# A change to a kernel

A Trainium2 kernel in raw Bass. Each change is traced through the code before it is run; then its result is given, and at the end why.

## The inputs

From the reference program:

~~~python
D_MODEL = 2048
BATCH = 1
SEQ = 256
DEPTH = 1
D_POOL = D_MODEL // 2
POOL_WINDOWS = (2, 4, 8, 16)
POOL_GROUPS = len(POOL_WINDOWS)
POOL_GW = D_POOL // POOL_GROUPS
D_HGRN = D_MODEL // 2
HGRN_HEAD_DIM = 128
HGRN_HEADS = D_HGRN // HGRN_HEAD_DIM
CHUNK = 64
D_IN = D_POOL + 4 * D_HGRN + 2 * D_MODEL
D_FF = ((8 * D_MODEL // 3 + 127) // 128) * 128
CONV_WIDTH = 3
PLE_DIM = 256
EPS = 1e-6
kernel_name = "hybrid_pool_hgrn2_gated_block"
_drawn_inputs = setup_inputs
def setup_inputs(seed: int = 0) -> dict:
    key = jax.random.key(seed)
    ks = jax.random.split(key, 24)
    f32 = jnp.float32
    def nrm(k, shape, scale):
        return jax.random.normal(k, shape, f32) * scale
    L = DEPTH
    return {
        "x": nrm(ks[0], (BATCH, SEQ, D_MODEL), 1.0),
        "p": nrm(ks[1], (DEPTH, BATCH, SEQ, PLE_DIM), 1.0),
        "ln_mix_w": 1.0 + nrm(ks[2], (L, D_MODEL), 0.02),
        "w_in": nrm(ks[3], (L, D_MODEL, D_IN), D_MODEL ** -0.5),
        "pool_mix_w": nrm(ks[4], (L, POOL_GROUPS, POOL_GW, POOL_GW), POOL_GW ** -0.5),
        "pool_scale": 1.0 + nrm(ks[5], (L, D_POOL), 0.02),
        "hgrn_lb_logits": nrm(ks[6], (DEPTH + 1, D_HGRN), 0.1),
        "hgrn_norm_w": 1.0 + nrm(ks[7], (L, D_HGRN), 0.02),
        "w_branch_a": nrm(ks[8], (L, D_POOL, D_MODEL), D_POOL ** -0.5),
        "w_branch_b": nrm(ks[9], (L, D_HGRN, D_MODEL), D_HGRN ** -0.5),
        "w_out": nrm(ks[10], (L, D_MODEL, D_MODEL), D_MODEL ** -0.5),
        "ln_ffn_w": 1.0 + nrm(ks[11], (L, D_MODEL), 0.02),
        "w_up": nrm(ks[12], (L, D_MODEL, 2 * D_FF), D_MODEL ** -0.5),
        "conv_w": nrm(ks[13], (L, CONV_WIDTH, 2 * D_FF), CONV_WIDTH ** -0.5),
        "conv_b": nrm(ks[14], (L, 2 * D_FF), 0.01),
        "w_down": nrm(ks[15], (L, D_FF, D_MODEL), D_FF ** -0.5),
        "ln_ple_w": 1.0 + nrm(ks[16], (L, D_MODEL), 0.02),
        "w_ple_gate": nrm(ks[17], (L, D_MODEL, D_MODEL), D_MODEL ** -0.5),
        "w_ple": nrm(ks[18], (L, PLE_DIM, D_MODEL), PLE_DIM ** -0.5),
        "ln_final_w": 1.0 + nrm(ks[19], (D_MODEL,), 0.02),
    }
def setup_inputs(seed=0):
    import zlib
    import numpy as np
    out = dict(_drawn_inputs(seed))
    spreads = {}
    factors = {'ln_mix_w': 3.473,
     'pool_scale': 59.1,
     'hgrn_norm_w': 78.232,
     'ln_ffn_w': 14.316,
     'conv_b': 27.988,
     'ln_ple_w': 200.0,
     'ln_final_w': 24.504,
     'w_ple_gate': 22.832,
     'p': 8.0,
     'w_ple': 8.0}
    for name, (base, spread) in spreads.items():
        noise = np.random.default_rng([zlib.crc32(name.encode()), seed]).standard_normal(out[name].shape)
        drawn = base * np.exp(spread * noise) if base else spread * noise
        out[name] = __import__('jax').numpy.asarray(drawn.astype(out[name].dtype))
    for name, factor in factors.items():
        out[name] = (out[name] * factor).astype(out[name].dtype)
    return out
~~~

## The kernel

This version passes the check below. Parts that the changes do not touch are left out, as marked.

~~~python
from contextlib import ExitStack
import concourse.bass as bass
import numpy as np
from concourse import mybir
ALU = mybir.AluOpType
ACT = mybir.ActivationFunctionType
AX_X = mybir.AxisListType.X
F32 = mybir.dt.float32
F32R = mybir.dt.float32r
I32 = mybir.dt.int32
P = 128
SEQ = 256
TB = SEQ // P
D = 2048
KD = D // P
D_POOL = 1024
D_HGRN = 1024
WINDOWS = (2, 4, 8, 16)
GW = D_POOL // len(WINDOWS)
HEADS = 8
CHUNK = 64
D_IN = D_POOL + 4 * D_HGRN + 2 * D
D_FF = ((8 * D // 3 + 127) // 128) * 128
KF = D_FF // P
PLE = 256
EPS = 1e-6
NCOL = 512
NQ = D // NCOL
FW = NCOL // 2
LAST_FW = D_FF % FW
HALVES = (64, 32, 16, 8, 4, 2, 1)
LN_MIN = 2.0 ** -64
RING = 4
LEAD = RING - 1
UK = KD // 2
UB = D_POOL // P // 2
UD = (KF + 1) // 2
NUP = (D_FF + FW - 1) // FW
MIX = 10 * UK
WOUT = MIX + NQ * 2 * (UK + UB)
UP = WOUT + NQ * UK
DOWN = UP + NUP * UK
GATE = DOWN + NQ * UD
UNITS = GATE + NQ * (UK + 1)
C_MIX = 10
C_WOUT = C_MIX + 4 * NQ
C_UP = C_WOUT + NQ
C_DOWN = C_UP + NUP
C_GATE = C_DOWN + NQ
COL_Q, COL_F, COL_I, COL_G = (D_POOL + j * D_HGRN for j in range(4))
COL_GA = D_POOL + 4 * D_HGRN
COL_GB = COL_GA + D
PROJ = [c + NCOL * g for g in range(2) for c in (COL_Q, COL_F, COL_I, COL_G)] + [0, NCOL]
END = [UK * (c + 1) for c in range(10)]
LEVEL0 = [END[4 * g + 1] + 5 + 2 * g for g in range(2)]
PV = [LEVEL0[g] + 26 for g in range(2)]
OBT = [PV[g] + 4 + 2 * g for g in range(2)]
def level_slot(g, l):
    return LEVEL0[g] + 3 * (l - 1)
def merge_slot(n, k):
    return MIX + n * 2 * (UK + UB) + (2 * UK - 1 if n and k == 0 else UK, 2 * UK, 2 * UK + UB, 2 * (UK + UB))[k]
def gate_unit(n, i, a=0):
    return MIX + n * 2 * (UK + UB) + 2 * i + a
OUT_ORDER = ([(i, a) for a in range(2) for i in range(2)] + [(i, a) for i in range(2, UK - 2) for a in range(2)]
             + [(i, a) for a in range(2) for i in range(UK - 2, UK)])
def out_unit(p, i, a=0):
    return WOUT + 2 * UK * p + OUT_ORDER.index((i, a))
def out_slot(n):
    return WOUT + 2 * UK * (n // 2) + 2 * UK - 2 + 2 * (n % 2)
X1_LAG = (2, 2, 1, 2)
def up_slot(j):
    return UP + UK * (j + 1)
def down_slot(n):
# ... lines 74 to 80 stand in the diff
N_OUTS = sum(map(len, OUT_AT))
SEVENS = ([gate_unit(n, i) for n in range(1, NQ) for i in GATES_AT] + [out_unit(p, i) for p in range(2) for i in OUT_AT[p]]
          + [down_unit(p, i) for p in range(2) for i in SEVEN_AT[p]])
SEVEN = {u: q for q, u in enumerate(SEVENS)}
OUT_FORMS = [2, 4, 3]
DOWN_FORMS = len(GATES_AT) + len(OUT_FORMS)
FORM = ([f for n in range(1, NQ) for f in range(len(GATES_AT))] + [len(GATES_AT) + OUT_FORMS.index(i) for p in range(2) for i in OUT_AT[p]]
        + [DOWN_FORMS + q for q in range(len(SEVENS) - N_GATES - N_OUTS)])
N_FORMS = FORM[-1] + 1
SUMS_AT = {MIX + 2 * UK - 5 + 3 * f: f for f in range(len(GATES_AT))}
SUMS_AT.update((WOUT + at, len(GATES_AT) + f) for f, at in enumerate([-12, -9, 12]))
SUMS_AT.update((max(u - 4, DOWN + UK), FORM[q]) for u, q in SEVEN.items() if u >= DOWN)
FIRST_FORM_AT = min(s for s in SUMS_AT if s >= DOWN)
# ... lines 94 to 100 stand in the diff
    return GATE + (UK + 1) * n + UK
def ple_slot(n):
    return gate_slot(n) + 1
def chunk_end(c):
    if c < C_MIX:
        return END[c]
    if c < C_WOUT:
        return merge_slot((c - C_MIX) // 4, (c - C_MIX) % 4)
    if c < C_UP:
        return out_slot(c - C_WOUT)
    if c < C_DOWN:
        return up_slot(c - C_UP)
    if c < C_GATE:
        return down_slot(c - C_DOWN)
    return (gate_slot, ple_slot)[(c - C_GATE) % 2]((c - C_GATE) // 2)
P_T = GATE + 4
X_TOK_AT = [gate_unit(NQ - 1, UK) + 2 * n + 4 for n in range(NQ)]
MIX_LAG = 7
PAD = max(WINDOWS)
SQ_AT = 6
MS_AT = SQ_AT + 4
STORE0 = MS_AT + 3
AUX_USES = sorted(
    [(MS_AT, "ms"), (STORE0 + 1, "qT0"), (END[4] + 2, "qT1")]
    + [(END[4 * g + 1] + 1, f"fT{g}") for g in range(2)]
    + [(LEVEL0[g] + 1, f"diag{g}") for g in range(2)]
    + [(level_slot(g, l) + 3, f"prod{g}.{l}") for g in range(2) for l in range(1, 9)]
    + [(PV[g], f"pv{g}") for g in range(2)]
    + [(OBT[g], f"obT{g}") for g in range(2)]
    + [(END[8 + g] + 1 + MIX_LAG * k, f"{('uT', 'mix')[k]}{g}") for g in range(2) for k in range(2)]
    + [(out_slot(n) + X1_LAG[n], f"x1T{n}") for n in range(NQ)]
    + [(UP + 5, "rB")]
)
AUX = {name: a for a, (_, name) in enumerate(AUX_USES)}
AUX_AT = {}
for _slot, _name in AUX_USES:
    AUX_AT.setdefault(_slot, []).append(_name)
assert len(AUX) == len(AUX_USES)
VECS = [("ln_mix", KD), ("ln_ffn", KD), ("ln_ple", KD), ("pool_scale", 8), ("hgrn_norm", 8), ("lb", 16)]
VCOL = {}
_n = 0
for _name, _rows in VECS:
    VCOL[_name] = _n
    _n += _rows
NVEC = _n
UP_PAIRS = (NUP - 2) // 2
X2_AT = {down_slot(n) + 2: n for n in range(NQ)}
MT_AT = {merge_slot(n, 3) + 2: n for n in range(NQ)}
GATES_COMBINE_AT = [gate_unit(n, GATES_AT[-1]) + 5 for n in range(NQ)]
OUT_COMBINE_AT = [out_unit(p, OUT_AT[p][-1]) + 5 for p in range(2)]
COMBINE_AT = [down_slot(2 * p) - 4 for p in range(2)]
SPLIT_TB = 3
def up_tile(j):
    return max(2 * j - 1, 0)
FILL = 312
def plus(base, per, it):
    return base if it is None else it * per + base
def build(nc, x, x_t, p_t, vecs, convs, w_in, pool_mix_w, w_branch_a, w_branch_b, w_out, w_up, w_down,
          w_ple_gate, w_ple, ln_final_w, ident_c, levels_c, counts_c, out):
    with ExitStack() as ctx:
        def sem(name):
            return ctx.enter_context(nc.semaphore(name))
        def sb(name, shape, dt=F32, where=ctx):
            return where.enter_context(nc.sbuf_tensor(name, shape, dt))
        ident = sb("ident", [P, P])
        vecT = sb("vecT", [P, NVEC])
        convT = sb("convT", [P, 4, 2 * KF])
        lbT = sb("lbT", [P, 2, HEADS])
        ssq = sb("ssq", [P, 4, TB, NQ])
# ... lines 170 to 183 left out
        xT = sb("xT", [P, KD, 2, SEQ], F32R)
        xT_hi, xT_lo = xT[:, :, 0, :], xT[:, :, 1, :]
        raw = sb("raw", [P, RING, 2, NCOL])
        w_hi = sb("w_hi", [P, RING, 2, NCOL], F32R)
        w_lo = sb("w_lo", [P, RING, 2, NCOL], F32R)
        early = ExitStack()
        x_all = sb("x_all", [P, KD + KD * SEQ], F32, early)
        ln_mix, x_raw = x_all[:, 0:KD], x_all[:, KD:].rearrange("p (k t) -> p k t", t=SEQ)
        early.close()
        mixer = ExitStack()
        yaT_hi = sb("yaT_hi", [P, 8, SEQ], F32R, mixer)
        yaT_lo = sb("yaT_lo", [P, 8, SEQ], F32R, mixer)
        obT_hi = sb("obT_hi", [P, 8, SEQ], F32R, mixer)
        obT_lo = sb("obT_lo", [P, 8, SEQ], F32R, mixer)
        pooling = ExitStack()
        wT = sb("wT", [P, 4, PAD + SEQ], F32, pooling)
        pooling.close()
        sig_a = sb("sig_a", [P, TB, NCOL], F32, mixer)
        sig_b = sb("sig_b", [P, TB, NCOL], F32, mixer)
        hg = ExitStack()
        tok = sb("tok", [P, TB, NCOL], F32, hg)
        qT = sb("qT", [P, 4, SEQ], F32, hg)
        kT = sb("kT", [P, 4, SEQ], F32, hg)
        bT = sb("bT", [P, 4, SEQ], F32, hg)
        dec = sb("dec", [P, 2, 4 * SEQ], F32, hg)
        scT = sb("scT", [P, 8, P], F32, hg)
        scX = sb("scX", [P, 4, P], F32, hg)
        v_tok = sb("v_tok", [P, TB, NCOL], F32, hg)
        g_tok = sb("g_tok", [P, TB, NCOL], F32, hg)
        scan_keep = sb("scan_keep", [P, P], F32, hg)
        levels = sb("levels", [P, len(HALVES), 2, P // 2], F32, hg)
        dT = sb("dT", [P, 4, SEQ], F32, hg)
        counts = sb("counts", [P, 4, PAD], F32, hg)
        uT = sb("uT", [P, 2, 4, PAD + SEQ], F32, hg)
        mixw = sb("mixw", [P, 4, 2, GW], F32, hg)
        hg.close()
        mg = ExitStack()
        mT_hi = sb("mT_hi", [P, KD, SEQ], F32R, mg)
        mT_lo = sb("mT_lo", [P, KD, SEQ], F32R, mg)
        m_tok = sb("m_tok", [P, TB, NCOL], F32, mg)
        mg.close()
        mixer.close()
        ffn = ExitStack()
        aT_hi = sb("aT_hi", [P, KF, SEQ], F32R, ffn)
        aT_lo = sb("aT_lo", [P, KF, SEQ], F32R, ffn)
        up_tmp = ExitStack()
        z = sb("z", [P, 4, SEQ], F32, up_tmp)
        cv = sb("cv", [P, 4, SEQ], F32, up_tmp)
        act_sig = sb("act_sig", [P, 2, SEQ], F32, up_tmp)
        act = sb("act", [P, 2, SEQ], F32, up_tmp)
        rB = sb("rB", [P, SEQ], F32, up_tmp)
        up_tmp.close()
        w_sums = sb("w_sums", [P, 4, NCOL], F32, ffn)
        a_sums = sb("a_sums", [P, 2, SEQ], F32, ffn)
        a_sums_hi = sb("a_sums_hi", [P, 2, 4, P], F32R, ffn)
        a_sums_lo = sb("a_sums_lo", [P, 2, 4, P], F32R, ffn)
        ffn.close()
        w_sums_hi, w_sums_lo = (xT[:, KD // 2 + 4 * k:KD // 2 + 4 * (k + 1), :, :].rearrange("p k h t -> p (k h t)")
                                .rearrange("p (a n) -> p a n", n=NCOL) for k in range(2))
        last = ExitStack()
        lnf = sb("lnf", [P, D], F32, last)
        sig_g = sb("sig_g", [P, TB, NCOL], F32, last)
        p_raw = sb("p_raw", [P, 2, SEQ], F32, last)
        pT_hi = sb("pT_hi", [P, 2, SEQ], F32R, last)
        pT_lo = sb("pT_lo", [P, 2, SEQ], F32R, last)
        last.close()
        main = ctx.enter_context(nc.psum_tensor("main", [P, 2, TB, NCOL], F32))
        aux = ctx.enter_context(nc.psum_tensor("aux", [P, 2, 2 * NCOL], F32))
        raw_full = [sem(f"raw_full{r}") for r in range(RING)]
        hi_full = sem("hi_full")
        lo_full = sem("lo_full")
        hi_negated, lo_added = sem("hi_negated"), sem("lo_added")
        units_done = sem("units_done")
        aux_ready = sem("aux_ready")
        x_in = [sem(f"x_in{i}") for i in range(UK)]
        raw_half = [sem(f"raw_half{r}") for r in range(RING)]
        junk_set, first_hi, hi_half, lo_half = map(sem, ("junk_set", "first_hi", "hi_half", "lo_half"))
        sq_part, sum_part = sem("sq_part"), sem("sum_part")
        const_in, vec_in, conv_in, tok_in, late_in, p_in, lnf_in, out_done = map(
            sem, ("const_in", "vec_in", "conv_in", "tok_in", "late_in", "p_in", "lnf_in", "out_done"))
        lb_ready, scan_keep_set, half_set = map(sem, ("lb_ready", "scan_keep_set", "half_set"))
        xT_hi_ready, xT_ready = map(sem, ("xT_hi_ready", "xT_ready"))
        tok_ready = sem("tok_ready")
        qT_ready, sig_f, gate_lin, gate_f, log_f, b_ready = map(
            sem, ("qT_ready", "sig_f", "gate_lin", "gate_f", "log_f", "b_ready"))
        arg_ready, dec_ready, qk_ready = map(sem, ("arg_ready", "dec_ready", "qk_ready"))
        arg_part = sem("arg_part")
        sc_zero, sc_ready, scX_ready = map(sem, ("sc_zero", "sc_ready", "scX_ready"))
        v_ready, g_sig, g_ready = map(sem, ("v_ready", "g_sig", "g_ready"))
        o_ready, o_sq, o_sum, o_ms, o_root, o_rstd, o_gated, o_normed = map(
            sem, ("o_ready", "o_sq", "o_sum", "o_ms", "o_root", "o_rstd", "o_gated", "o_normed"))
        obT_hi_ready, obT_ready = map(sem, ("obT_hi_ready", "obT_ready"))
        pad_set, uT_ready, sums_ready, means_ready, dT_ready, yaT_hi_ready, yaT_ready = map(
            sem, ("pad_set", "uT_ready", "sums_ready", "means_ready", "dT_ready", "yaT_hi_ready", "yaT_ready"))
        gates_ready, gated, m_ready, mT_hi_ready, mT_ready = map(
            sem, ("gates_ready", "gated", "m_ready", "mT_hi_ready", "mT_ready"))
        x_new, sq_ready, ms_sum, ms_ready, root_ready, rstd_ready = map(
            sem, ("x_new", "sq_ready", "ms_sum", "ms_ready", "root_ready", "rstd_ready"))
        z_half, z_read, z_ready, conv0, conv1, conv2, sig_u, prod_u, act_ready, aT_hi_ready, aT_ready = map(
            sem, ("z_half", "z_read", "z_ready", "conv0", "conv1", "conv2", "sig_u", "prod_u", "act_ready", "aT_hi_ready", "aT_ready"))
        pT_hi_ready, pT_ready, sig_ready, emb_ready, y_pre = map(
            sem, ("pT_hi_ready", "pT_ready", "sig_ready", "emb_ready", "y_pre"))
        w_diffs, w_summed, w_sums_hi_ready, w_sums_ready, w_sums_done = map(
            sem, ("w_diffs", "w_summed", "w_sums_hi_ready", "w_sums_ready", "w_sums_done"))
        a_joined, a_sum_part, a_summed, a_sums_hi_ready, a_sums_ready = map(
            sem, ("a_joined", "a_sum_part", "a_summed", "a_sums_hi_ready", "a_sums_ready"))
        x2_turned, copied, combined = map(sem, ("x2_turned", "copied", "combined"))
        m_turned, gate_sums = sem("m_turned"), sem("gate_sums")
        gate_done, ple_done, end_sq, base_sum, base_ready, end_ms, end_root, end_rstd = map(
            sem, ("gate_done", "ple_done", "end_sq", "base_sum", "base_ready", "end_ms", "end_root", "end_rstd"))
        y_low, y_high = sem("y_low"), sem("y_high")
        newton = sem("newton")
        def row_tiles(w):
            return w[0].rearrange("(k p) n -> p k n", p=P)
        w_in_v, w_a_v, w_b_v, w_out_v = map(row_tiles, (w_in, w_branch_a, w_branch_b, w_out))
        w_up_v, w_down_v, w_pg_v, w_ple_v = map(row_tiles, (w_up, w_down, w_ple_gate, w_ple))
        def aux_flat(name):
            return aux[:, AUX[name] % 2, :]
        def aux_blocks(name, n=4):
            return aux[:, AUX[name] % 2, 0:n * SEQ].rearrange("p (b t) -> p b t", t=SEQ)
        def aux_arrived(eng, name, it=None):
            eng.wait_ge(aux_ready, plus(AUX[name] + 1, 2, it))
        def lo_arrived(eng, u, it=None):
            if it is None and u in LO_BY_DMA:
                eng.wait_ge(lo_added, 16 * (LO_BY_DMA.index(u) + 1))
            else:
                eng.wait_ge(lo_full, plus(lo_split(u), 2 * UK, it))
        def chunk_done(eng, c, it=None):
            eng.wait_ge(units_done, plus(chunk_end(c), 2 * UK, it))
        def main_acc(c, tb, width=NCOL):
            if C_MIX <= c < C_WOUT and (c - C_MIX) % 4 >= 2:
                return aux[:, 1 - (c - C_MIX) % 2, tb * NCOL:tb * NCOL + width]
            return main[:, c % 2, tb, 0:width]
        def gate_product(k):
            return aux[:, 1 - k % 2, (k // 2) * NCOL:(k // 2 + 1) * NCOL]
        def m_blocks():
            return aux[:, 0, :].rearrange("p (b t) -> p b t", t=SEQ)
        def sums_parts(q):
            if q < N_GATES:
                return gate_sums_hi, gate_sums_lo
            return w_sums_hi, w_sums_lo
        def form_place(f):
            return 2 if f == 2 else f % 2
        def form_parts(f):
            if f == 2:
                return [t[:, KD - 4:KD - 2, :].rearrange("p k (h t) -> p (k h) t", t=P) for t in (mT_hi, mT_lo)]
            return a_sums_hi[:, f % 2], a_sums_lo[:, f % 2]
        def form_before(f):
            return max(e for e in range(f) if form_place(e) == form_place(f))
        def down_acc(n, tb):
            return main[:, n, tb, :] if n < 2 else aux[:, n - 2, tb * NCOL:(tb + 1) * NCOL]
        def product(p, k):
            return main[:, k // 2, k % 2, :] if p else aux[:, k // 2, (k % 2) * NCOL:(k % 2 + 1) * NCOL]
        def x2_blocks(n):
            flat = main[:, n, :, :].rearrange("p b n -> p (b n)") if n < 2 else aux[:, n - 2, :]
            return flat.rearrange("p (b t) -> p b t", t=SEQ)
        def last_ple(b):
            return main[:, (C_GATE + 1) % 2, 1 - b, 0:FW]
        def up_acc(j, b=slice(0, 4)):
            banks = aux[:].rearrange("p a (b n) -> p (a b) n", n=NCOL) if j % 2 else main[:].rearrange("p a b n -> p (a b) n")
            return banks[:, b, :]
        def width_of(u, it):
            return 2 * LAST_FW if it is None and UP <= u < UP + UK else NCOL
        def cols(n):
            return slice(n * NCOL, (n + 1) * NCOL)
        def in_time(tb):
            return slice(2 * P - 1, P - 1, -1) if tb else slice(0, P)
        def groups(ap, m):
            return ap.rearrange("p h (n a m) -> p h n a m", a=2, m=m)
        def keys_and_queries(l):
            e = dec[:, l % 2, :].rearrange("p (k h t) -> p k h t", k=2, h=4)
            return [groups(e[:, k], HALVES[l - 1]) for k in range(2)]
        def first_and_second(t, l):
            return [groups(t[:, :, tb * P:(tb + 1) * P], HALVES[l - 1]) for tb in range(TB)]
        def halves(ap, m):
            return ap.rearrange("p (n a m) -> p n a m", a=2, m=m)
        bT_flat = bT[:].rearrange("p h t -> p (h t)")
        kT_flat = kT[:].rearrange("p h t -> p (h t)")
        qT_flat = qT[:].rearrange("p h t -> p (h t)")
        o_heads = dec[:, 0, :].rearrange("p (b n) -> p b n", b=TB)
        block = ctx.enter_context(nc.Block())
        @block.sync
        def _(sp):
            def slot_split(u, it=None):
                if u >= RING:
                    lo_arrived(sp, u - RING, it)
                if u - RING in SEVEN and it is None:
                    sp.wait_ge(w_summed, 2 * (SEVEN[u - RING] + 1))
            def rows(u, w, k, col):
                slot_split(u)
                n = min(2, w.shape[1] - k)
                sp.dma_start(raw[:, u % RING, 0:n, :], w[:, k:k + n, col:col + NCOL]).then_inc(raw_full[u % RING], 32)
            def up_unit(u, k, col, width, it=None):
                def src(c):
                    at = slice(c, c + width) if it is None else bass.ds(it * (2 * FW) + c, width)
                    return w_up_v[:, k:k + 2, at]
                slot_split(u, it)
                sp.dma_start(raw[:, u % RING, :, 0:width], src(col)).then_inc(raw_full[u % RING], 16)
                sp.dma_start(raw[:, u % RING, :, width:2 * width], src(D_FF + col)).then_inc(raw_full[u % RING], 16)
# ... lines 383 to 386 left out
            def x_tok_piece(u):
                if u in X_TOK_AT:
                    n = X_TOK_AT.index(u)
                    sp.wait_ge(w_sums_done, 2 * N_GATES)
                    sp.dma_start(x_tok[:, :, cols(n)], x_v[:, :, cols(n)]).then_inc(tok_in, 16)
            def half_rows(u):
                slot_split(u)
                at = slice(PROJ[0], PROJ[0] + NCOL)
                if u:
                    sp.dma_start(raw[:, u % RING, 0, :], w_in_v[:, 2 * u, at]).then_inc(raw_half[u % RING], 16)
                sp.dma_start(raw[:, u % RING, 1, :], w_in_v[:, 2 * u + 1, at]).then_inc(raw_full[u % RING], 32)
# ... lines 398 to 402 left out
            for u in range(UK, MIX):
                rows(u, w_in_v, 2 * (u % UK), PROJ[u // UK])
# ... lines 405 to 411 left out
            for n in range(NQ):
                if n:
                    for i in range(UK):
                        for col in (COL_GA, COL_GB):
                            rows(u, w_in_v, 2 * i, col + n * NCOL)
                            u += 1
                for w, k, col in ((w_in_v, UK, COL_GA), (w_in_v, UK, COL_GB), (w_a_v, UB, 0), (w_b_v, UB, 0))[2 if n else 0:]:
                    for i in range(k):
                        rows(u, w, 2 * i, col + n * NCOL)
                        x_tok_piece(u)
                        u += 1
            for p in range(2):
                for i, a in OUT_ORDER:
                    rows(u, w_out_v, 2 * i, (2 * p + a) * NCOL)
# ... lines 426 to 436 left out
            for p in range(2):
                for i in range(UD):
                    for a in range(2):
                        rows(u, w_down_v, 2 * i, (2 * p + a) * NCOL)
                        u += 1
            for n in range(NQ):
                for i in range(UK):
                    rows(u, w_pg_v, 2 * i, n * NCOL)
# ... lines 445 to 449 left out
                rows(u, w_ple_v, 0, n * NCOL)
# ... lines 451 to 468 left out
        def _(pe):
# ... lines 470 to 515 left out
            def row_tile(u, c, i, n, hi, lo, k, a, tb, width=NCOL, tiles=2):
# ... lines 517 to 519 left out
                wh = w_hi[:, u % RING, a, 0:width]
                wl = w_lo[:, u % RING, a, 0:width]
# ... lines 522 to 531 left out
            def first_row_tile():
                wh, wl = w_hi[:, 0, 0, :], w_lo[:, 0, 0, :]
# ... lines 534 to 576 left out
            def ring_tile(u, t):
                return w_hi[:, u % RING, t, :], w_lo[:, u % RING, t, :]
# ... lines 579 to 589 left out
            def down_seven(u, p, i, a):
                q = SEVEN[u - a]
                first, end = i == SEVEN_AT[p][0], i == SEVEN_AT[p][-1]
# ... lines 593 to 605 left out
            def down_sums(u, p, i, half):
                q = SEVEN[u]
                first, end = i == SEVEN_AT[p][0], i == SEVEN_AT[p][-1]
# ... lines 609 to 688 left out
            def up_rows(j, u, i, it=None, blocks=4):
# ... lines 690 to 694 left out
                def long_rows():
                    for a in range(2):
                        k = 2 * i + a
                        for b in range(blocks):
                            mm = pe.matmul(up_acc(j, b), w_hi[:, u % RING, a, b * P:(b + 1) * P],
                                           xT[:, k, :, :].rearrange("p h t -> p (h t)"), start=(k == 0), stop=(k == KD - 1))
                    return mm
                def short_rows():
                    for a in range(2):
                        k = 2 * i + a
                        for b in range(blocks):
                            mm = pe.matmul(up_acc(j, b)[:, 0:SEQ], w_lo[:, u % RING, a, b * P:(b + 1) * P], xT[:, k, 0, :],
# ... lines 707 to 831 left out
            for n in range(NQ):
# ... lines 833 to 855 left out
                for k, (hi, lo) in enumerate(((yaT_hi, yaT_lo), (obT_hi, obT_lo))):
# ... lines 857 to 892 left out
            for p in range(2):
# ... lines 894 to 897 left out
                for i in range(UD):
                    if p == 0:
                        pe.wait_ge(aT_ready, min(i + 2, NUP))
                    for a in range(2):
                        if i in SEVEN_AT[p]:
# ... lines 903 to 923 left out
            for tb in range(TB):
# ... lines 925 to 938 left out
                for b in range(2):
# ... lines 940 to 942 left out
                    for a in range(2):
                        wh, wl = (w[:, (u + SPLIT_TB) % RING, a, b * FW:(b + 1) * FW] for w in (w_hi, w_lo))
# ... lines 945 to 950 left out
        def _(ac):
            def split_hi(u, it=None):
                if u >= UNITS:
                    return
                ac.wait_ge(raw_full[u % RING], plus(32 * (u // RING + 1), 32 * (2 * UK // RING), it))
                if u >= RING:
                    ac.wait_ge(units_done, plus(u - RING + 1, 2 * UK, it))
                w = width_of(u, it)
                if it is None and u - 1 in SEVEN:
                    ac.activation(w_hi[:, u % RING, 1, :], raw[:, u % RING, 1, :], ACT.Copy).then_inc(hi_full, 1)
                    return
                ac.activation(w_hi[:, u % RING, :, 0:w], raw[:, u % RING, :, 0:w], ACT.Copy).then_inc(hi_full, 1)
                if it is None and u in LO_BY_DMA:
                    ac.activation(w_lo[:, u % RING, :, :], raw[:, u % RING, :, :], ACT.Copy, scale=-1.0).then_inc(hi_negated, 1)
# ... lines 965 to 983 left out
            def half_hi(u):
                ac.wait_ge(raw_half[u % RING], 16 * (u // RING + 1))
                if u >= RING:
                    ac.wait_ge(units_done, u - RING + 1)
                ac.activation(w_hi[:, u % RING, 0, :], raw[:, u % RING, 0, :], ACT.Copy).then_inc(hi_half, 1)
                ac.wait_ge(raw_full[u % RING], 32 * (u // RING + 1))
                ac.activation(w_hi[:, u % RING, 1, :], raw[:, u % RING, 1, :], ACT.Copy).then_inc(hi_full, 1)
# ... lines 991 to 1100 left out
            def slot(s):
# ... lines 1102 to 1116 left out
                for n in range(1, NQ):
# ... lines 1118 to 1122 left out
                    for k, sig in enumerate((sig_a, sig_b)):
# ... lines 1124 to 1128 left out
                for p in range(2):
                    if s == OUT_COMBINE_AT[p] - 1:
                        done = 2 * (N_GATES + sum(map(len, OUT_AT[:p + 1])))
# ... lines 1132 to 1180 left out
            ac.dma_start(raw[:, 0, 0, :], w_in_v[:, 0, PROJ[0]:PROJ[0] + NCOL]).then_inc(raw_half[0], 16)
# ... lines 1182 to 1185 left out
            ac.activation(w_hi[:, 0, 1, :], raw[:, 0, 1, :], ACT.Copy).then_inc(hi_full, 1)
# ... lines 1187 to 1229 left out
        def _(dve):
            def split_lo(u, it=None):
                if u >= UNITS or (it is None and u in LO_BY_DMA):
# ... lines 1233 to 1235 left out
                if it is None and u - 1 in SEVEN:
                    dve.tensor_tensor(w_lo[:, u % RING, 1, :], raw[:, u % RING, 1, :], w_hi[:, u % RING, 1, :].bitcast(F32),
                                      ALU.subtract).then_inc(lo_full, 1)
                    return
                dve.tensor_tensor(w_lo[:, u % RING, :, 0:w], raw[:, u % RING, :, 0:w], w_hi[:, u % RING, :, 0:w].bitcast(F32),
                                  ALU.subtract).then_inc(lo_full, 1)
            def half_lo(u):
                dve.wait_ge(hi_half, u)
                dve.tensor_tensor(w_lo[:, u % RING, 0, :], raw[:, u % RING, 0, :], w_hi[:, u % RING, 0, :].bitcast(F32),
                                  ALU.subtract).then_inc(lo_half, 1)
                dve.wait_ge(hi_full, u + 1)
                dve.tensor_tensor(w_lo[:, u % RING, 1, :], raw[:, u % RING, 1, :], w_hi[:, u % RING, 1, :].bitcast(F32),
                                  ALU.subtract).then_inc(lo_full, 1)
            def sum_rows(q):
# ... lines 1250 to 1252 left out
                dve.tensor_tensor(x_raw[:, 0:4, :], x_raw[:, 0:4, :], x_raw[:, 4 * q:4 * q + 4, :], ALU.add).then_inc(sum_part, 1)
                if q == 3:
                    for n in (2, 1):
                        dve.wait_ge(sum_part, 5 - n)
                        dve.tensor_tensor(x_raw[:, 0:n, :], x_raw[:, 0:n, :], x_raw[:, n:2 * n, :], ALU.add).then_inc(sum_part, 1)
# ... lines 1258 to 1274 left out
            def rsqrt(ms, first, tmp, dst, done):
                step(dve.tensor_tensor(tmp, first, first, ALU.mult))
                step(dve.scalar_tensor_tensor(out=tmp, in0=tmp, scalar=-0.5, in1=ms, op0=ALU.mult, op1=ALU.mult))
                dve.scalar_tensor_tensor(out=dst, in0=tmp, scalar=1.5, in1=first, op0=ALU.add, op1=ALU.mult).then_inc(done, 1)
            def mean_square(norm):
# ... lines 1280 to 1282 left out
                dve.tensor_scalar(st[:, 1, :], st[:, 2, :], 1.0 / D, EPS, ALU.mult, ALU.add).then_inc(ms_ready, 1)
# ... lines 1284 to 1286 left out
            def exponents(g, l):
# ... lines 1288 to 1302 left out
                else:
# ... lines 1304 to 1312 left out
                    dve.tensor_tensor(ev[:, :, 0, :], ev[:, :, 0, :], end1, ALU.add)
                    dve.tensor_tensor(ev[:, :, 2, :], bv[:, :, 2, :], end2, ALU.add).then_inc(arg_ready, 1)
# ... lines 1315 to 1333 left out
            def hgrn(g, s):
                c = 4 * g
                if s == END[c + 1] + 2:
                    dve.wait_ge(sig_f, 2 * (g + 1))
                    for h in range(4):
                        lb, oml = (lbT[:, k, 4 * g + h:4 * g + h + 1] for k in range(2))
                        dve.tensor_scalar(kT[:, h, :], kT[:, h, :], oml, None, ALU.mult)
                        last_op = dve.tensor_scalar(bT[:, h, :], bT[:, h, :], oml, lb, ALU.mult, ALU.add)
# ... lines 1342 to 1344 left out
                if s == END[c + 1] + 4:
                    dve.wait_ge(log_f, g + 1)
                    dve.wait_ge(scan_keep_set, 2)
                    for h in range(4):
                        for tb in range(TB):
                            b = bT[:, h, in_time(tb)]
                            last_op = dve.tensor_tensor_scan(b, scan_keep[:], b, 0.0, ALU.mult, ALU.add)
# ... lines 1352 to 1366 left out
                if s == PV[g] + 1:
# ... lines 1368 to 1372 left out
                    dve.tensor_scalar(nrm[:, 1, :], nrm[:, 2, :], 1.0 / P, EPS, ALU.mult, ALU.add).then_inc(o_ms, 1)
# ... lines 1374 to 1382 left out
            def window_sums(g, step):
# ... lines 1384 to 1393 left out
                dve.tensor_tensor(dst[:, :, PAD:], src[:, :, PAD:], src[:, :, PAD - d:PAD - d + SEQ], ALU.add).then_inc(sums_ready, 1)
# ... lines 1395 to 1413 left out
            def up_post(j, i, it=None):
                nf = 2 if j else 1
                f0 = lambda f: slice(f, f + 1) if it is None else bass.ds(it * 4 + f, 1)
                if i == 0:
                    dve.wait_ge(z_half, plus(j + 1, 2, it))
                    zs, acc = z[:, 0:2 * nf, :], up_acc(j, slice(0, 2 * nf))
                    dve.tensor_tensor(zs, acc[:, :, 0:SEQ], zs, ALU.add).then_inc(z_read, 1)
# ... lines 1421 to 1423 left out
                if i == 2:
                    dve.wait_ge(conv0, plus(j + 1, 2, it))
                    for tap, done in ((1, conv1), (0, conv2)):
                        d = 2 - tap
                        for b in range(2 * nf):
                            f = up_tile(j) + b % nf + KF * (b // nf)
                            last_op = dve.scalar_tensor_tensor(
                                out=cv[:, b, d:SEQ], in0=z[:, b, 0:SEQ - d], scalar=convT[:, tap, f0(f)],
                                in1=cv[:, b, d:SEQ], op0=ALU.mult, op1=ALU.add)
# ... lines 1433 to 1443 left out
            def weight_diffs(u):
                q, a, b = SEVEN[u], u % RING, u % RING + 1
                if q:
                    dve.wait_ge(w_sums_ready, 2 * q)
                dve.tensor_tensor(w_sums[:, 0:2, :], raw[:, b, 0:2, :], raw[:, a:b + 1, 0, :], ALU.subtract).then_inc(w_diffs, 1)
                dve.wait_ge(w_diffs, q + 1)
                dve.tensor_tensor(w_sums[:, 2, :], raw[:, b, 1, :], w_sums[:, 0, :], ALU.subtract).then_inc(w_summed, 1)
                dve.wait_ge(w_summed, 2 * q + 1)
                dve.tensor_tensor(w_sums[:, 3, :], raw[:, a, 1, :], w_sums[:, 2, :], ALU.subtract).then_inc(w_summed, 1)
            def join_parts(f):
# ... lines 1454 to 1459 left out
                else:
                    u = SEVENS[FORM.index(f)]
# ... lines 1462 to 1469 left out
                dve.tensor_tensor(a_sums[:], hi[:, k:k + 2, :].bitcast(F32), lo[:, k:k + 2, :].bitcast(F32),
                                  ALU.add).then_inc(a_joined, 1)
            def act_sums(q):
# ... lines 1473 to 1476 left out
                dve.tensor_tensor(a22, a21, a22, ALU.add).then_inc(a_sum_part, 1)
# ... lines 1478 to 1495 left out
            def add_up(out, a, b):
                combines[0] += 1
                return dve.tensor_tensor(out, a, b, ALU.add).then_inc(combined, 1)
# ... lines 1499 to 1512 left out
            def sum_gates(n, k):
# ... lines 1514 to 1516 left out
                for tb in range(TB):
                    dve.tensor_tensor((sig_a, sig_b)[k][:, tb, :], main[:, k, tb, :], t[2 * tb + k], ALU.add).then_inc(gate_sums, 1)
            def out_add(n):
                chunk_done(dve, C_WOUT + n)
                dve.wait_ge(combined, combines[0])
                for tb in range(TB):
                    dve.tensor_tensor(x_tok[:, tb, cols(n)], main_acc(C_WOUT + n, tb), x_tok[:, tb, cols(n)], ALU.add).then_inc(x_new, 1)
            def combine(p, part, out=False):
# ... lines 1525 to 1527 left out
                def add(out, a, b):
                    combines[0] += 1
                    return dve.tensor_tensor(out, a, b, ALU.add).then_inc(combined, 1)
                if part == 0:
# ... lines 1532 to 1534 left out
                    add(x_tok[:, 0, c0], t[0], x_tok[:, 0, c0])
                    add(t[0], p6, t[0])
                if part == 1:
                    dve.wait_ge(combined, combines[0])
                    add(t[1], p5, t[0])
                    add(t[2], p7, t[0])
                if part == 2:
                    dve.wait_ge(combined, combines[0])
                    add(t[3], p5, t[2])
                    add(x_tok[:, 0, c1], x_tok[:, 0, c1], t[1])
                if part == 3:
# ... lines 1546 to 1548 left out
                    add(x_tok[:, 1, c0], x_tok[:, 1, c0], t[2])
                    add(x_tok[:, 1, c1], x_tok[:, 1, c1], t[3])
# ... lines 1551 to 1554 left out
            def slot(s):
# ... lines 1556 to 1562 left out
                if s in GATES_COMBINE_AT[1:]:
                    combine_gates(GATES_COMBINE_AT.index(s), 0)
# ... lines 1565 to 1602 left out
                if s == 10:
                    dve.wait_ge(lb_ready, 2)
                    dve.tensor_scalar(lbT[:, 1, :], lbT[:, 0, :], -1.0, 1.0, ALU.mult, ALU.add).then_inc(lb_ready, 1)
                if s == MS_AT + 1:
                    aux_arrived(dve, "ms")
                    dve.tensor_scalar(st[:, 1, :], aux_flat("ms")[:, 0:TB], 1.0 / D, EPS, ALU.mult, ALU.add).then_inc(ms_ready, 1)
# ... lines 1609 to 1628 left out
                for n in range(NQ):
# ... lines 1630 to 1635 left out
                    if s == merge_slot(n, 3):
# ... lines 1637 to 1639 left out
                        dve.tensor_tensor(m_tok[:], sig_a[:], sig_b[:], ALU.add).then_inc(m_ready, 1)
                    for norm, c, at, name, vec in ((1, C_WOUT + n, out_slot(n), f"x1T{n}", "ln_ffn"),
                                                   (2, C_DOWN + n, down_slot(n), f"x2T{n}", "ln_ple")):
                        if s == at:
                            if norm == 2:
                                chunk_done(dve, c)
                                dve.wait_ge(combined, combines[0])
                                for tb in range(TB):
                                    dve.tensor_tensor(x_tok[:, tb, cols(n)], down_acc(n, tb), x_tok[:, tb, cols(n)],
                                                      ALU.add).then_inc(x_new, 1)
# ... lines 1650 to 1655 left out
                    if s == ple_slot(n) and n < NQ - 1:
# ... lines 1657 to 1660 left out
                        for tb in range(TB):
                            dve.wait_ge(emb_ready, 2 * n + tb + 1)
                            dve.tensor_tensor(x_tok[:, tb, cols(n)], x_tok[:, tb, cols(n)], sig_g[:, tb, :], ALU.add).then_inc(x_new, 1)
# ... lines 1664 to 1668 left out
                    if s == ple_slot(n) + 3 and n == NQ - 2:
# ... lines 1670 to 1672 left out
                        dve.tensor_scalar(base[:, 1, :], base[:, 0, :], 1.0 / D, EPS, ALU.mult, ALU.add).then_inc(base_ready, 1)
# ... lines 1674 to 1682 left out
            dve.tensor_copy(w_hi[:, 0, 0, :], raw[:, 0, 0, :]).then_inc(first_hi, 1)
            dve.wait_ge(first_hi, 1)
            dve.tensor_tensor(w_lo[:, 0, 0, :], raw[:, 0, 0, :], w_hi[:, 0, 0, :].bitcast(F32), ALU.subtract).then_inc(lo_half, 1)
            x_lo(0)
            dve.wait_ge(hi_full, 1)
            dve.tensor_tensor(w_lo[:, 0, 1, :], raw[:, 0, 1, :], w_hi[:, 0, 1, :].bitcast(F32), ALU.subtract).then_inc(lo_full, 1)
# ... lines 1689 to 1700 left out
            def end_embed(tb, at, count, ple):
# ... lines 1702 to 1705 left out
                dve.tensor_tensor(xs, xs, sig, ALU.add).then_inc(x_new, 1)
            def end_mean(tb, b, src, dst, count, done):
                dve.wait_ge(end_sq, count)
                dve.scalar_tensor_tensor(out=dst, in0=ssq_end[:, tb, b:b + 1], scalar=1.0 / D, in1=src,
                                         op0=ALU.mult, op1=ALU.add).then_inc(done, 1)
# ... lines 1711 to 1713 left out
                rsqrt(st[:, 1, t], st[:, 0, t], st[:, 3, t], rstd[:, 3, t], end_rstd)
                dve.wait_ge(end_rstd, tb + 1)
            def end_scale(tb):
                xs = x_tok[:, tb, cols(NQ - 2)]
                dve.tensor_scalar(xs, xs, rstd[:, 3, tb:tb + 1], None, ALU.mult).then_inc(y_high, 1)
                xs = x_tok[:, tb, cols(NQ - 1)]
                dve.scalar_tensor_tensor(out=xs, in0=xs, scalar=rstd[:, 3, tb:tb + 1], in1=lnf[:, cols(NQ - 1)],
                                         op0=ALU.mult, op1=ALU.mult).then_inc(y_high, 1)
            dve.wait_ge(base_ready, 1)
            dve.wait_ge(ple_done, 1)
            dve.wait_ge(sig_ready, 2 * NQ - 1)
            end_embed(0, slice(0, NCOL), 1, main_acc(C_GATE + 1, 0))
            end_mean(0, 0, base[:, 1, 0:1], st[:, 1, 0:1], 1, end_ms)
            end_rsqrt(0)
            dve.wait_ge(y_pre, TB * (NQ - 1))
            end_scale(0)
            dve.wait_ge(ple_done, 2)
            dve.wait_ge(sig_ready, 2 * NQ)
            end_embed(1, slice(0, FW), 2, last_ple(0))
            dve.wait_ge(ple_done, 3)
            end_embed(1, slice(FW, NCOL), 3, last_ple(1))
            end_mean(1, 0, base[:, 1, 1:2], base[:, 0, 1:2], 2, base_sum)
            dve.wait_ge(base_sum, 2)
            end_mean(1, 1, base[:, 0, 1:2], st[:, 1, 1:2], 3, end_ms)
            end_rsqrt(1)
            end_scale(1)
        @block.gpsimd
        def _(pool):
            def power(base, dst, done):
                pool.tensor_tensor(dst, base, minus_half[:, 0:base.shape[1]], ALU.pow).then_inc(done, 1)
            def root(norm):
                pool.wait_ge(ms_ready, norm + 1)
                power(st[:, 1, :], st[:, 0, :], root_ready)
            pool.memset(minus_half[:], -0.5).then_inc(half_set, 1)
            for t in (uT[:, 0], uT[:, 1], wT[:]):
                pool.memset(t[:, :, 0:PAD], 0.0).then_inc(pad_set, 1)
            pool.memset(scan_keep[:], 1.0).then_inc(scan_keep_set, 1)
            pool.wait_ge(scan_keep_set, 1)
            pool.memset(scan_keep[:].rearrange("p (n m) -> p n m", m=CHUNK)[:, :, 0:1], 0.0).then_inc(scan_keep_set, 1)
            pool.wait_ge(half_set, 1)
            root(0)
            for g in range(2):
                if g:
                    pool.wait_ge(aux_ready, AUX["pv0"] + 1)
                pool.memset(scT[:], 0.0).then_inc(sc_zero, 1)
                for l in range(1, 9):
                    pool.wait_ge(dec_ready, 8 * g + l)
                    if l < 8:
                        (keys, queries), k, q = keys_and_queries(l), first_and_second(kT, l), first_and_second(qT, l)
                        for tb in range(TB):
                            to = keys[:, :, :, tb, :]
                            pool.tensor_tensor(to, to, k[tb][:, :, :, tb, :], ALU.mult)
                            to = queries[:, :, :, 1 - tb, :]
                            last_op = pool.tensor_tensor(to, to, q[tb][:, :, :, 1 - tb, :], ALU.mult)
                        last_op.then_inc(qk_ready, 1)
                    else:
                        e = halves(dec[:, l % 2, :], P)
                        pool.tensor_tensor(e[:, :, 0, :], e[:, :, 0, :], halves(kT_flat, P)[:, :, 0, :], ALU.mult)
                        pool.tensor_tensor(e[:, :, 1, :], e[:, :, 1, :], halves(qT_flat, P)[:, :, 1, :], ALU.mult).then_inc(qk_ready, 1)
                pool.wait_ge(o_ms, g + 1)
                power(nrm[:, 1, :], nrm[:, 0, :], o_root)
                pool.wait_ge(g_ready, 2 * (g + 1))
                pool.tensor_tensor(dec[:, 0, :], dec[:, 0, :], g_tok[:].rearrange("p b n -> p (b n)"), ALU.mult).then_inc(o_gated, 1)
            def product(j, nf, it=None):
                pool.wait_ge(conv2, plus(j + 1, 1, it))
                pool.tensor_tensor(act[:, 0:nf, :], cv[:, 0:nf, :], cv[:, nf:2 * nf, :], ALU.mult).then_inc(prod_u, 1)
            root(1)
            product(0, 1)
            with pool.Fori(0, NUP - 1) as it:
                product(1, 2, it)
            for k, u in enumerate(LO_BY_DMA):
                pool.wait_ge(hi_negated, k + 1)
                pool.dma_start(w_lo[:, u % RING, :, :], raw[:, u % RING, :, :], accum_op=ALU.add).then_inc(lo_added, 16)
            root(2)
            for tb in range(TB):
                pool.wait_ge(end_ms, tb + 1)
                power(st[:, 1, tb:tb + 1], st[:, 0, tb:tb + 1], end_root)
_INS = ["w_in", "pool_mix_w", "w_branch_a", "w_branch_b", "w_out", "w_up", "w_down", "w_ple_gate", "w_ple", "ln_final_w"]
def laid_out(inputs):
    v = {n: np.asarray(inputs[n]) for n in ("x", "p", "ln_mix_w", "ln_ffn_w", "ln_ple_w", "pool_scale", "hgrn_norm_w",
                                            "hgrn_lb_logits", "conv_w", "conv_b")}
    rows = [v[n].reshape(-1, P) for n in ("ln_mix_w", "ln_ffn_w", "ln_ple_w", "pool_scale", "hgrn_norm_w", "hgrn_lb_logits")]
    conv = np.concatenate([v["conv_w"][0], v["conv_b"]], 0).reshape(4, 2 * KF, P)
    turned = np.concatenate([v["x"][0, 0:P], v["x"][0, :P - 1:-1]], 0)
    return {"x": v["x"], "x_t": np.concatenate([v["ln_mix_w"].reshape(KD, P).T, turned.T.reshape(KD, P, SEQ).transpose(1, 0, 2).reshape(P, KD * SEQ)], 1),
            "p_t": v["p"][0, 0].T.reshape(2, P, SEQ).transpose(1, 0, 2),
            "vecs": np.concatenate(rows, 0).T, "convs": conv.transpose(2, 0, 1)}
def shape_constants():
    s, t = np.arange(P)[:, None], np.arange(P)[None, :]
    masks = []
    for m in HALVES:
        same, left = s // (2 * m) == t // (2 * m), s % (2 * m) < m
        masks.append(np.stack([(same & left)[:, np.arange(P) % (2 * m) >= m], (same & ~left)[:, np.arange(P) % (2 * m) < m]], 1))
    counts = [[w / min(t + 1, w) for t in range(PAD)] for w in WINDOWS]
    return (np.eye(P, dtype=np.float32), np.stack(masks, 1).astype(np.float32),
            np.broadcast_to(np.asarray(counts, np.float32), (P, 4, PAD)))
def kernel(**inputs):
    import concourse.bacc as bacc
    from concourse.bass_utils import run_bass_kernel_spmd
    nc = bacc.Bacc("TRN2", target_bir_lowering=False, num_devices=1)
    arrays, args = {}, []
    constants = dict(zip(("ident_c", "levels_c", "counts_c"), shape_constants()))
    for name, a in list(laid_out(inputs).items()) + [(n, inputs[n]) for n in _INS] + list(constants.items()):
        a = np.ascontiguousarray(a)
        arrays[f"in_{name}"] = a
        args.append(nc.dram_tensor(f"in_{name}", a.shape, mybir.dt.from_np(a.dtype), kind="ExternalInput").ap())
    out = nc.dram_tensor("out_0", (1, SEQ, D), F32, kind="ExternalOutput").ap()
    build(nc, *args, out)
    r = run_bass_kernel_spmd(nc, [arrays], core_ids=[0])
    return r.results[0]["out_0"]
~~~

## The check

Each version is built for the chip and then run in the instruction-level simulator with its race detector on. The run must end, and the outputs must be finite and agree with the reference within bounds. A version can fail by a data race, a semaphore race, a deadlock, NaN or inf, wrong values, a read of memory that it has not written, or a refusal by the build. The simulator fills memory that was never written with NaN and refuses most reads of bytes that still belong to an earlier tile. The race detector takes semaphore waits and drains, with what follows from them, as order. Queue order serves between TensorE's matmuls and transposes, except in the row-tile case below; on another engine it does not order a compute instruction's write after an earlier compute instruction's read, whatever the distance. It also counts as data races, when nothing orders them, two engines on one PSUM bank and 32-partition quadrant, reads included; two matmuls from different row tiles of one tiling mode into one bank and quadrant; and two Pool instructions in which different Q7 cores both read or both write the same 16 partitions, the cores being counted from each operand's start partition. A wait on an engine's compute instruction covers its earlier compute instructions. Most reads of SBUF or PSUM bytes last written under another tensor's name are refused, padding included.

## Change 1, to the kernel above

~~~diff
--- before.py
+++ after.py
@@ -74,7 +74,7 @@
     return DOWN + 2 * UD * (n // 2) + 2 * UD - 1 + n % 2
 def down_unit(p, i, a=0):
     return DOWN + 2 * UD * p + 2 * i + a
-SEVEN_AT = ((5, 8, 11, 14, 17), (5, 8, 11, 14, 17))
+SEVEN_AT = ((5, 8, 11, 14, 17), (3, 6, 9, 12, 14, 17))
 GATES_AT = (1, 3, 5)
 OUT_AT = ((2, 4), (3,))
 N_GATES = len(GATES_AT) * (NQ - 1)
@@ -94,7 +94,7 @@
 N_SEVEN = [N_GATES + N_OUTS + len(SEVEN_AT[0]), len(SEVENS)]
 COMBINED_OUT = 4 * (NQ - 1)
 COMBINED0 = COMBINED_OUT + 16
-LO_BY_DMA = [down_unit(p, i, 1) for p in range(2) for i in (6, 9, 12, 15, 18)]
+LO_BY_DMA = [down_unit(p, i, 1) for p, rows in enumerate([(6, 9, 12, 15, 18), (4, 5, 7, 8, 10, 11, 13, 16, 18)]) for i in rows]
 def lo_split(u):
     return u + 1 - sum(v <= u for v in LO_BY_DMA)
 def gate_slot(n):
~~~

### Trace

1. Hunk one alters `SEVEN_AT[1]` from (5, 8, 11, 14, 17) to (3, 6, 9, 12, 14, 17). It touches `SEVENS`, `SEVEN`, `FORM`, `SUMS_AT`, `N_SEVEN`, the slots of `w_sums*` and `a_sums*`, and the seven-product branches. Hunk two alters `LO_BY_DMA`: for p = 1 the rows become 4, 5, 7, 8, 10, 11, 13, 16, 18. It touches `lo_split`, `hi_negated`, `lo_added`, and the `raw` and `w_lo` ring slots.

2. Numbers: D_FF = 5504, KF = 43, UD = 22, RING = 4. With units counted from DOWN, p = 1 row i is units 44+2i and 45+2i. Seven units become 50, 56, 62, 68, 72, 78. DMA units for p = 0 are 13, 19, 25, 31, 37; for p = 1 they are 53, 55, 59, 61, 65, 67, 71, 77, 81.

3. Does a DMA unit coincide with the second unit of a seven pair, where `split_hi` returns early at `u - 1 in SEVEN` and never increments `hi_negated`? The rows are disjoint: {3,6,9,12,14,17} against {4,5,7,8,10,11,13,16,18}. All are below 21, the single-tile row. No lost increment.

4. Do the counts follow? `lo_split(u)` subtracts DMA units at or below u, `split_lo` returns for exactly those, and `N_SEVEN[1]` is `len(SEVENS)`. They are derived, so the list lengths agree.

5. Forms: p = 0 gives five, p = 1 now six. Sums for rows 12 and 14 are formed at slots 64 and 68, with alternating `f % 2`. The nearest same-place reuse is row 9 (unit 62) against row 14's form at slot 68. `SUMS_AT` keys stay distinct. The smallest gap is now four units, 68 to 72; `weight_diffs` is held by `w_sums_ready >= 2 * q`. The PE and ACT waits on `w_sums_hi` are left out, so this place is not settled by printed lines. Gate rows 1, 3, 5 also put seven units four apart, but that alone does not settle it.

6. Does the raw slot of a seven pair survive? For u = 50, `slot_split(54)` waits `w_summed >= 2 * (SEVEN[50] + 1)`. `slot_split(55)` follows on the same sequencer, so both slots are held until the sums have read them.

7. DMA path, first trip in the unchanged part: unit 13 then 19. Pool runs `wait_ge(hi_negated, k + 1)`, then `dma_start(w_lo..., raw..., accum_op=ALU.add).then_inc(lo_added, 16)`. Every such DMA shares the one semaphore. What keeps the second from being in flight with the first? `split_hi(19)` waits `units_done >= 19 - 4 + 1 = 16` (from DOWN), so unit 13 is done, its DMA landed and was consumed. Distance six units: closed.

8. Same question for 53 and 55, indices 5 and 6. `split_hi(55)` waits `units_done >= 52`, so units through 51 are done; unit 53 need not be. Its other wait is `raw_full[55 % 4]`, fed by `rows(55)`, whose `slot_split(55)` waits on unit 51's low part. Neither names 53's DMA. ACT then increments `hi_negated`, and Pool, which waits on nothing else, issues the second DMA. Both can be in flight.

9. Who waits? `slot_split(57)` runs `lo_arrived(sp, 53)`: `lo_added >= 16 * 6 = 96`. The earlier five give 80, and the missing 16 can come from 53's engines or from 55's. The Trainium skill's DMA page says two in-flight DMAs sharing a semaphore can satisfy the earlier threshold before the earlier data has landed, and that two DMAs through one engine or queue are not ordered. So the wait can be met by different increments. SP could then overwrite `raw` slot 1 while 53's accumulate still reads it; that data race is a consequence.

10. Could unprinted ACT work between the two splits order them? The seven at 56 needs `raw` unit 57, whose load is issued after the low part of 53, but `split_hi(55)` precedes `split_hi(57)`. Left-out lines of `slot` on ACT are not guessed at; no printed line orders the pair.

11. Other trips: 59/61 (needs units through 57 done) and 65/67 (through 63) have the same hole. 55→59, 61→65, 67→71 and 77→81 are four apart, so `units_done >= u - 3` covers the earlier unit. 71→77 is six. The last trip is safe, three middle pairs are not.

12. Weighing: a deadlock through the tighter 68/72 seven spacing is only possible through unseen lines. The adjacent DMA units break the one-in-flight property of `lo_added` on every printed path, first at units 53 and 55. The forecast is a semaphore race on `lo_added`, ahead of any data race that follows from it.

Verdict before the run: it fails with a semaphore race (chance of passing: 17 in 100).

### Result

The version failed with a semaphore race.

~~~text
SemaphoreRace: SP (I-891) waits for semaphore $107 lo_added >= 96, which can be met by Pool (I-10494) (incremented it to 96) and also by Pool (I-10496) (incremented it to 112): on hardware the wait may pass after either.
~~~

## Trying a fix

Steps 8 and 9 found this: SP I-891 is `slot_split(57)` waiting for 96, Pool I-10494 is unit 53's accumulate and I-10496 unit 55's, reaching 112. Hunk two's adjacent rows caused it. Pool must await each DMA's full count before the next, which also covers 59/61 and 65/67.

~~~diff
--- before.py
+++ after.py
@@ -1784,4 +1784,6 @@
             for k, u in enumerate(LO_BY_DMA):
                 pool.wait_ge(hi_negated, k + 1)
+                if k:
+                    pool.wait_ge(lo_added, 16 * k)
                 pool.dma_start(w_lo[:, u % RING, :, :], raw[:, u % RING, :, :], accum_op=ALU.add).then_inc(lo_added, 16)
             root(2)
~~~

Before DMA k, Pool waits for 16 * k, the total of all earlier ones. Every later increment is thus ordered after those that `lo_arrived` counts, for all 14 units. Counts are unchanged, and an issued accumulate needs nothing further from Pool, so no cycle arises. The remaining risk is hidden behind the first fault: the form and `w_sums` reuse between seven units 68 and 72, whose waits are partly left out. A pass is likely. Chance of passing: 84 in 100.

The patched version passed the check.

The pass confirms that the wait for `16 * k` in Pool removes the race, and no second fault showed; the patched version was not run on a chip. The patch cures the fault and keeps both hunks. It gives up the overlap of neighbouring accumulates. "Pool must await" is too strong: a semaphore per ring slot would also do. The forecast's risk at units 68 and 72 was a guess about left-out waits.

## Why change 1 failed

The rule is that a wait for at least a count of DMA increments is safe only if each increment it did not count is ordered after the wait or after the increments it counted. The Trainium skill's DMA page gives the reason: two DMAs in flight on one semaphore can fill the count together. Before the change the DMA units were at least six apart, so `units_done` had the earlier unit finished before the later was negated.

A chip can be harmed: the same page reports stale reads from such sharing on trn2. Here SP could overwrite `raw` under unit 53's accumulate (not run).

The trace in hindsight. The forecast was right, by the real cause. Steps 8 and 9 decided it, and they hold. Step 7's "landed and was consumed" rests on the left-out PE wait for the low part. Step 10 left unseen ACT lines open, and the result shows that they do not order the pair. Step 5's doubt about sums four units apart is settled for the simulator: the patched version keeps those rows and passes. Step 9's follow-on overwrite of `raw` is closed there too, since Pool issues no accumulate before the earlier ones have reached their full count.

To carry over. When a change packs DMAs that share one completion semaphore closer together, check that each later DMA is still ordered after the earlier one's full count or after the waits that count it; where the spacing falls below the ring depth that gave this order, make the issuing engine wait for the earlier full count, or give each ring slot its own semaphore and count.
